# A change to a kernel

A Trainium2 kernel in raw Bass. Each change is traced through the code before it is run; then its result is given, and at the end why.

## The inputs

From the reference program:

~~~python
D_MODEL = 1024
BATCH = 1
SEQ = 1024
DEPTH = 2
DEC_BATCH = 8
DEC_SEQ = 8
PAST_LEN = 8192
PAGE_SIZE = 128
N_EVEN = (DEPTH + 1) // 2
N_ODD = DEPTH // 2
RET_HEADS = 4
RET_DK = D_MODEL // 16
RET_DV = D_MODEL // 8
RET_KEY = RET_HEADS * RET_DK
RET_VALUE = RET_HEADS * RET_DV
RET_CHUNK = 128
ROPE_BASE = 10000.0
LRU_WIDTH = D_MODEL // 2
LRU_BLOCKS = 8
LRU_BLOCK = LRU_WIDTH // LRU_BLOCKS
CONV_W = 4
LRU_C = 8.0
GLA_HEADS = 4
GLA_KEY = D_MODEL // 2
GLA_VALUE = D_MODEL
GLA_DK = GLA_KEY // GLA_HEADS
GLA_DV = GLA_VALUE // GLA_HEADS
GLA_RANK = 16
GLA_TAU = 16.0
GLA_CHUNK = 64
D_FF = 4 * D_MODEL
EPS = 1e-6
EVEN_IN = 2 * RET_KEY + 2 * RET_VALUE + 2 * LRU_WIDTH
EVEN_SPLITS = (RET_KEY, 2 * RET_KEY, 2 * RET_KEY + RET_VALUE, 2 * RET_KEY + 2 * RET_VALUE,
               2 * RET_KEY + 2 * RET_VALUE + LRU_WIDTH)
EVEN_MIX = RET_VALUE + LRU_WIDTH
ODD_IN = 2 * GLA_KEY + 2 * GLA_VALUE + GLA_RANK
kernel_name = 'hybrid_retention_rglru_gla_decode_step'
~~~

The reference program's inputs, by name, type and shape:

~~~text
x_prompt: float32 [1, 1024, 1024]
x_sample: float32 [8, 8, 1024]
state_ret: float32 [1, 8, 4, 64, 128]
state_lru: float32 [1, 8, 512]
state_conv: float32 [1, 8, 3, 512]
state_gla: float32 [1, 8, 4, 128, 256]
norm_mix: float32 [2, 1024]
norm_mlp: float32 [2, 1024]
norm_final: float32 [1024]
w_in_even: float32 [1, 1024, 2560]
w_out_even: float32 [1, 1024, 1024]
conv_w: float32 [1, 4, 512]
conv_b: float32 [1, 512]
lru_w_a: float32 [1, 8, 64, 64]
lru_b_a: float32 [1, 512]
lru_w_i: float32 [1, 8, 64, 64]
lru_b_i: float32 [1, 512]
lru_lambda: float32 [1, 512]
w_in_odd: float32 [1, 1024, 3088]
gla_w_gate2: float32 [1, 16, 512]
gla_b_gate: float32 [1, 512]
gla_norm: float32 [1, 256]
w_out_odd: float32 [1, 1024, 1024]
w_up: float32 [2, 1024, 4096]
w_down: float32 [2, 4096, 1024]
~~~

## The kernel

This version passes the check below. Parts that the changes do not touch are left out, as marked.

~~~python
from contextlib import ExitStack
import numpy as np
import concourse.bass as bass
from concourse import mybir
ALU = mybir.AluOpType
ACT = mybir.ActivationFunctionType
AX = mybir.AxisListType
F32 = mybir.dt.float32
F32R = mybir.dt.float32r
P = 128
D = 1024
KT = D // P
SEQ = 1024
NS, LS = 8, 8
TS = NS * LS
T = SEQ + TS
PAST = 8192
EPS = 1e-6
GROUPS = [(0, 384), (384, 384), (768, T - 768)]
CH = 128
CHUNKS = [(c * CH, CH) for c in range(SEQ // CH)] + [(SEQ, TS)]
LAST = len(CHUNKS) - 1
RH, RDK, RDV = 4, 64, 128
HALF = RDK // 2
GH, GDK, GDV = 4, 128, 256
LT = 4
LEVELS = 7
SLEVELS = 3
TAU = 16.0
FF = 4 * D
FCH = 4
NFC = FF // (FCH * P)
N_EVEN_IN = 20
N_OUT = 8
N_MLP = 2 * FF // P
N_ODD_IN = 25
B_EVEN_IN = 0
B_EVEN_OUT = B_EVEN_IN + N_EVEN_IN
B_MLP0 = B_EVEN_OUT + N_OUT
B_ODD_IN = B_MLP0 + N_MLP
B_ODD_OUT = B_ODD_IN + N_ODD_IN
B_MLP1 = B_ODD_OUT + N_OUT
N_STEPS = B_MLP1 + N_MLP
MLP_BODY = ([("up", 1, j) for j in range(4)] + [("down", 0, j) for j in range(4)]
            + [("up", 2, j) for j in range(4)] + [("down", 1, j) for j in range(4)])
MLP_HEAD = [("up", 0, j) for j in range(4)]
MLP_TAIL = [("up", 7, j) for j in range(4)] + [("down", 6, j) for j in range(4)] + [("down", 7, j) for j in range(4)]
MLP_TURNS = (NFC - 2) // 2
SECOND = (B_EVEN_IN + 1, B_MLP0 + 1, B_ODD_IN + 1, B_MLP1 + 1)
MS_BANK = (6, 7, 6)
def second(n):
    return isinstance(n, int) and n in SECOND
C_NORM = 0
C_CW = 40
C_CB = 56
C_BA = 60
C_BI = 64
C_LAM = 68
C_BG = 72
C_GN = 76
N_PRM = 78
A_ID, A_MASK, A_MASKS = 0, 128, 640
A_DQ, A_DQS, A_DK, A_DKS = 896, 1024, 1088, 1216
A_HM, A_OH, A_GC = 1280, 1284, 1292
N_CSA = 1294
G_ID, G_MASK = 0, P
G_MASKS = G_MASK + CH + LEVELS * CH // 2
G_OH = G_MASKS + TS + SLEVELS * TS // 2
G_RS = G_OH + NS
N_CSG = G_RS + TS
N_CST = max(N_CSA, N_CSG)
# ... lines 72 to 84 left out
def odd_units():
    units = [("low",)] + [("q", 0), ("k", 0), ("v", 0, 0), ("v", 0, 1)]
    for h in range(GH):
        if h < GH - 1:
            units += [("q", h + 1), ("k", h + 1)]
        if h:
            units += [("r", 2 * h - 2), ("r", 2 * h - 1)]
        if h < GH - 1:
            units += [("v", h + 1, 0), ("v", h + 1, 1)]
        else:
            units += [("r", 2 * h), ("r", 2 * h + 1)]
    return units
UNITS = odd_units()
UNIT_AT = {u: n for n, u in enumerate(UNITS)}
def odd_schedule():
    S = lambda unit: [("S", UNIT_AT[unit], g) for g in range(3)]
    def levels(kind, e, *vs):
        return [(kind, e, v) for v in vs]
    every = range(LEVELS)
# ... lines 104 to 155 left out
def build(nc, xT, ws, prm_in, csa, csg, cs_in, wla, wli, wg2_in, st_ret, st_lru, st_conv, st_gla,
          yT, retp_o, rets_o, lru_o, conv_o, glap_o, glas_o, x_spill):
    ctx = ExitStack()
    with ctx:
        def sb(name, shape, dt=F32):
            return ctx.enter_context(nc.sbuf_tensor(name, shape, dt))
        def freed(name, shape, dt=F32):
            with nc.sbuf_tensor(name, shape, dt) as t:
                return t
        def sem(name):
            return ctx.enter_context(nc.semaphore(name))
        X = sb("X", [P, 8, T])
        RA0 = freed("RA0", [P, 2, 8, T], F32R)
        GA = freed("GA", [P, 16, T])
        RA1 = sb("RA1", [P, 2, 8, T], F32R)
        EB = freed("EB", [P, 16, T])
        RB = sb("RB", [P, 2, 8, T], F32R)
        WR = sb("WR", [P, 2, 1024])
        WH = sb("WH", [P, 2, 1024], F32R)
        WL = sb("WL", [P, 2, 1024], F32R)
        CST = sb("CST", [P, N_CST])
        RS = sb("RS", [P, T])
        LW = freed("LW", [P, 2, 4, P])
        KV = freed("KV", [P, 768])
        MK = freed("MK", [P, 1024])
        TR = sb("TR", [P, T])
        PRM = sb("PRM", [P, N_PRM])
        ONES = sb("ONES", [P, P])
        ZERO = sb("ZERO", [P, 2])
        EPST = sb("EPST", [P, 2])
        N_SMALL = 3456
        EV = freed("EV", [P, N_SMALL])
        OD = sb("OD", [P, N_SMALL])
        SR = EV[:, 0:256].rearrange("p (a d) -> p a d", a=2)
        SC = EV[:, 256:768]
        KM = [EV[0:TS, 768:1024], EV[0:TS, 1368:1624]]
        SM = EV[:, 1024:1368]
        MIXED = [4, 5, 6, 7, 0, 1, 2, 3]
        PS = ctx.enter_context(nc.psum_tensor("PS", [P, 8, 512], F32))
        SQT = TR[:, :]
        CO = SM[:, 0:108].rearrange("p (f s w) -> p f s w", f=4, s=9)
        LO = SM[:, 108:144].rearrange("p (f s) -> p f s", f=4)
        H0 = SM[:, 144:176].rearrange("p (f s) -> p f s", f=4)
        CV = SM[:, 176:272].rearrange("p (f s w) -> p f s w", f=4, s=8)
        LV = SM[:, 272:336].rearrange("p (v f) -> p v f", f=4)
        TM = SM[:, 336:344]
# ... lines 202 to 204 left out
        gemm_done, psum_free = sem("gemm_done"), sem("psum_free")
        h_high, h_low = sem("h_high"), sem("h_low")
        square_ready, square_used = sem("square_ready"), sem("square_used")
        ms_done, rs_log, rs_ready = sem("ms_done"), sem("rs_log"), sem("rs_ready")
# ... lines 209 to 214 left out
        dve_step, act_step = sem("dve_step"), sem("act_step")
# ... lines 216 to 233 left out
        gkv_turned, gkv_copied, gsc_done, gsc_masked = sem("gkv_turned"), sem("gkv_copied"), sem("gsc_done"), sem("gsc_masked")
        gu_done, gs_updated, go_done, go_copied = sem("gu_done"), sem("gs_updated"), sem("go_done"), sem("go_copied")
# ... lines 236 to 239 left out
        def prm(c):
            return PRM[:, c:c + 1]
        def grp(g):
            s, n = GROUPS[g]
            return slice(s, s + n)
        def bank_free(n, g, o, two, after_two):
            if two and o == 1:
                return 6 * n + g + 1
            if second(n - 1):
                return 6 * n - 12 + 2 * (g + 1)
            return 6 * n - 6 + (4 + g if after_two else 2 * (g + 1))
        def bank(n, g):
            return 3 + g if second(n) else g
        even = even_schedule()
        odd = odd_schedule()
        RST = [EB[:, 4 + a, 0:NS * P].rearrange("p (b d) -> p b d", b=NS) for a in range(2)]
        def even_tile(u):
            return X[:, u, :] if u < 8 else EB[:, u - 8, :]
        QD = EB[:, 14:16, :].rearrange("p a t -> p (a t)")[:, 0:2048].rearrange("p (c a n) -> p c a n", c=2, a=2)
        gQ = lambda h: GA[:, 0 + 2 * (h % 2), :]
        gK = lambda h: GA[:, 1 + 2 * (h % 2), :]
        gV = lambda e: GA[:, 4 + e, :]
        GLR = GA[0:16, 6, :]
        gscr = GA[:, 7:16, :].rearrange("p a t -> p (a t)")
        at = [0]
        def take(n):
            at[0] += n
            return gscr[:, at[0] - n:at[0]]
        gLV = [take(LEVELS * 384).rearrange("p (l n) -> p l n", l=LEVELS) for _ in range(2)]
        gSB = take(NS * GDV).rearrange("p (b d) -> p b d", b=NS)
        gQD, gKD = [take(384) for _ in range(2)], [take(384) for _ in range(2)]
        gST = take(GDV)
        WG2 = OD[0:16, 0:512]
        gB, gTA, gTB = (OD[:, 512 + 384 * j:512 + 384 * (j + 1)] for j in range(3))
        gKVT = OD[:, 1664:2048]
        gSQ = OD[:, 2048:2816]
        gKM = OD[0:TS, 2816:3072].rearrange("p (two d) -> p two d", two=2)
        gSC = take(CH)
        GDEC = take(16)
        gRT = [take(384), OD[:, 3072:3456]]
        gRR = GA[:, 0:2, :]
        def odd_dst(u, g):
            unit = UNITS[u]
            if unit[0] == "low":
                return GA[:, 6, grp(g)]
            if unit[0] == "r":
                t = unit[1]
                return gRR[:, t - 6, grp(g)] if t >= 6 else gRT[(3 * t + g) % 2][:, 0:GROUPS[g][1]]
            dst = gQ(unit[1]) if unit[0] == "q" else gK(unit[1]) if unit[0] == "k" else gV(unit[2])
            return dst[:, grp(g)]
        def level_size(g, v):
            s, size = GROUPS[g]
            return size if 2 << v <= LS else min(size, SEQ - s)
        def halves(ap, v):
            w = ap.rearrange("p (b two n) -> p b two n", two=2, n=1 << v)
            return w[:, :, 0, :], w[:, :, 1, :]
        def turn_and_score(pe, mm, c, ident):
            s, n = CHUNKS[c]
            pe.wait_ge(decay_done, 1)
            pe.wait_ge(psum_free, 6 * 16)
            pe.wait_ge(csa_loaded, 16)
            if c:
# ... lines 302 to 315 left out
        def sample_bank(b, a):
            return ((7, 3), (4, 5))[b % 2][a]
        def gu_chunk(h, c):
            return (LAST + NS) * h + c
        def updates_by(e):
            h, g = divmod(e, 3)
            return gu_chunk(h, 3 * (g + 1)) if g < 2 else gu_chunk(h + 1, 0)
        def logits_before(h, c):
            at = odd.index(("C2", h, c) if c < LAST else ("CS", h))
            return sum(item[0] == "L" for item in odd[:at])
        def norms_before(h, c):
            at = odd.index(("C2", h, c) if c < LAST else ("CS", h))
            return sum(item[0] == "GNM" for item in odd[:at])
        def made(unit):
            return 6 * (B_ODD_IN + UNIT_AT[unit] + 1)
        block = ctx.enter_context(nc.Block())
        @block.sync
        def _(sp):
            def load(n, slot):
                sp.dma_start(WR[:, slot, :], ws[bass.ts(n, P), :]).then_inc(w_loaded[slot], 16)
            load(0, 0)
            sp.wait_ge(x_loaded[1], 16)
            load(1, 1)
            sp.dma_start(CST[:, 0:N_CSA], csa).then_inc(csa_loaded, 16)
            sp.dma_start(H0, st_lru).then_inc(small_loaded, 16)
            sp.dma_start(CV, st_conv).then_inc(small_loaded, 16)
# ... lines 342 to 361 left out
        def _(pool):
            def parts(n, half, slot, first):
                pool.wait_ge(w_loaded[slot], 16 * half + 16)
                if not first:
                    pool.wait_ge(gemm_done, 6 * n - 6)
                nc.gpsimd.tensor_tensor(WH[:, slot, :], WR[:, slot, :], ZERO[:, 0:1].to_broadcast([P, 1024]),
                                        ALU.add).then_inc(w_high, 1)
                pool.wait_ge(w_high, n + 1)
                nc.gpsimd.tensor_tensor(WL[:, slot, :], WR[:, slot, :], WH[:, slot, :].bitcast(F32),
                                        ALU.subtract).then_inc(w_split, 1)
# ... lines 372 to 380 left out
        def _(pe):
            def mm(out, lhsT, rhs, start, stop):
                return nc.tensor.matmul(out, lhsT, rhs, start=start, stop=stop, skip_group_check=True)
            def group(n, slot, g, src, tiles, w0, o=0, two=False, after_two=False, signal=2):
                if g == 0 and o == 0:
                    pe.wait_ge(w_split, n + 1)
                if not second(n):
                    pe.wait_ge(psum_free, bank_free(n, g, o, two, after_two))
                s, size = GROUPS[g]
                out = PS[:, bank(n, g), 0:size]
                for j, k in enumerate(tiles):
# ... lines 392 to 396 left out
                    last = mm(out, wl, hi, False, j == len(tiles) - 1)
                last.then_inc(gemm_done, signal)
            def step(n, slot, src, after_two=False, norm=None):
                for g in range(3):
                    group(n, slot, g, src, range(KT), 0, after_two=after_two)
                    if g == 0 and norm is not None:
                        rms_end(norm)
            def first_step(n, src, f, norm=None, after_two=False, order=range(KT)):
                slot = n % 2
                pe.wait_ge(w_split, n + 1)
                for at, k in enumerate(order):
                    pe.wait_ge(h_low, 8 * f + at + 1)
                    for g, (s, size) in enumerate(GROUPS):
                        if at == 0 and n:
                            pe.wait_ge(psum_free, bank_free(n, g, 0, False, after_two))
                        out = PS[:, g, 0:size]
                        wh, wl = WH[:, slot, k * P:(k + 1) * P], WL[:, slot, k * P:(k + 1) * P]
# ... lines 414 to 417 left out
                        if at == KT - 1:
                            last.then_inc(gemm_done, 2)
                if norm is not None:
                    rms(norm)
            def rms_group(g):
                s, size = GROUPS[g]
                nc.tensor.matmul(PS[:, MS_BANK[g], 0:size], ONES[:, :], RS[:, s:s + size],
                                 start=True, stop=True).then_inc(ms_done, 1)
            def rms(r):
                pe.wait_ge(consts_set, 2)
                pe.wait_ge(square_used, 7 * (r + 1))
                rms_group(0)
                rms_group(1)
            def rms_end(r):
                pe.wait_ge(rs_log, 3 * r + 1)
                rms_group(2)
# ... lines 434 to 458 left out
            for item in even:
# ... lines 460 to 469 left out
                elif kind == "GATE":
# ... lines 471 to 473 left out
                    for g, (s, size) in enumerate(GROUPS):
                        if f == 0 and g == 0:
                            pe.wait_ge(psum_free, 6 * 2)
                        if f or g:
                            pe.wait_ge(gates_read, 2 * (3 * f + g))
                        for w in range(2):
                            nc.tensor.matmul(PS[:, 3 + w, 0:size], LW[:, w, f, :], EB[:, 12 + f, s:s + size],
                                             start=True, stop=True).then_inc(gates_done, 1)
                elif kind == "R1":
                    turn_and_score(pe, mm, item[1], ident)
# ... lines 484 to 489 left out
                elif kind == "R2":
                    c = item[1]
                    pe.wait_ge(kv_copied, 2 * (c + 1))
                    for a in range(2):
                        mm(PS[:, 7 if a == 0 else 3, :], KV[:, 128 * a:128 * (a + 1)], KV[:, 256:768],
                           True, True).then_inc(u_done, 1)
                    pe.wait_ge(sc_masked, c + 1)
                    for h in range(RH):
# ... lines 498 to 500 left out
                elif kind == "RLAST":
# ... lines 502 to 509 left out
                    for b in range(NS):
# ... lines 511 to 523 left out
                        for a in range(2):
                            mm(PS[:, sample_bank(b, a), :], KM[b % 2][:, 128 * a:128 * (a + 1)], KV[0:TS, 256:768],
                               True, True).then_inc(ub_done, 1)
                elif kind == "RNORM":
                    pe.wait_ge(sb_updated, NS)
                    pe.wait_ge(o_copied, LAST + 1)
                    for h in range(RH):
# ... lines 531 to 533 left out
                        for g, (s, size) in enumerate(GROUPS):
                            nc.tensor.matmul(PS[:, 3 + g, 0:size], ONES[:, :], EB[:, h % 2, s:s + size],
                                             start=True, stop=True).then_inc(rn_ms, 1)
            for m in range(N_OUT):
                n = B_EVEN_OUT + m
# ... lines 539 to 544 left out
            for item in odd:
# ... lines 546 to 555 left out
                elif kind == "L":
                    h, g = divmod(item[1], 3)
                    s, size = GROUPS[g]
                    pe.wait_ge(psum_free, made(("low",)))
                    pe.wait_ge(g_loaded, 16)
                    if item[1]:
# ... lines 562 to 566 left out
                    nc.tensor.matmul(PS[:, 7, 0:size], WG2[:, GDK * h:GDK * (h + 1)], GLR[:, s:s + size],
                                     start=True, stop=True).then_inc(lg_done, 1)
                elif kind == "C1":
                    h, c = item[1:]
# ... lines 571 to 574 left out
                    loc = s - GROUPS[g][0]
                    pe.wait_ge(qk_ready, e + 1)
                    pe.wait_ge(psum_free, made(("v", h, 1)))
                    pe.wait_ge(csg_loaded, 16)
                    if k:
                        pe.wait_ge(gkv_copied, k)
                    nc.tensor.transpose(PS[0:n, 5, 0:128], gKD[e % 2][:, loc:loc + n], ident)
                    for v in range(2):
                        last = nc.tensor.transpose(PS[0:n, 5, 128 * (v + 1):128 * (v + 2)], gV(v)[:, s:s + n], ident)
                    last.then_inc(gkv_turned, 1)
                    if k:
                        pe.wait_ge(gsc_masked, k)
                    flat = PS[:, 3:5, :].rearrange("p a b -> p (a b)")
                    nc.tensor.matmul(flat[0:n, 0:n], gK(h)[:, s:s + n], gQ(h)[:, s:s + n], start=True, stop=True)
                    for v in range(LEVELS if c < LAST else SLEVELS):
                        pe.wait_ge(lev_ready, LEVELS * e + v + 1)
                        both = gLV[e % 2][:, v, loc:loc + n]
                        at = n + n // 2 * v
                        out = flat[0:n, at:at + n // 2].rearrange("p (b n) -> p b n", n=1 << v)
                        last = nc.tensor.matmul(out, both, halves(both, v)[1], start=True, stop=True)
                    last.then_inc(gsc_done, 1)
                    if k:
                        pe.wait_ge(go_copied, k)
                    if 0 < c < LAST:
                        pe.wait_ge(gs_updated, gu_chunk(h, c))
                        for v in range(2):
                            mm(PS[:, 6, 128 * v:128 * v + n], gST[:, 128 * v:128 * (v + 1)], gQD[e % 2][:, loc:loc + n],
                               v == 0, False)
                elif kind == "C2":
                    h, c = item[1:]
                    k = 9 * h + c
                    pe.wait_ge(gkv_copied, k + 1)
                    pe.wait_ge(gs_updated, gu_chunk(h, c))
                    pe.wait_ge(lg_read, logits_before(h, c))
                    pe.wait_ge(gn_log, norms_before(h, c))
                    mm(PS[:, 7, 0:256], gKVT[:, 0:128], gKVT[:, 128:384], True, True).then_inc(gu_done, 1)
                    pe.wait_ge(gsc_masked, k + 1)
                    for v in range(2):
                        last = mm(PS[:, 6, 128 * v:128 * (v + 1)], gKVT[:, 128 * (v + 1):128 * (v + 2)], gSC[:, :],
                                  c == 0 and v == 0, v == 1)
                    last.then_inc(go_done, 1)
                elif kind == "CS":
                    h = item[1]
                    k = 9 * h + LAST
                    pe.wait_ge(gkv_copied, k + 1)
                    pe.wait_ge(gsc_masked, k + 1)
                    for v in range(2):
                        mm(PS[:, 6, 128 * v:128 * v + TS], gKVT[0:TS, 128 * (v + 1):128 * (v + 2)], gSC[0:TS, 0:TS],
                           v == 0, False)
                elif kind == "CB":
                    h, b = item[1:]
                    e = 3 * h + 2
                    loc = SEQ - GROUPS[2][0] + LS * b
                    if b == 0:
                        pe.wait_ge(gsb_loaded, 16 * (h + 1))
                    for v in range(2):
                        last = mm(PS[:, 6, 128 * v + LS * b:128 * v + LS * (b + 1)],
                                  gSB[:, b, 128 * v:128 * (v + 1)], gQD[e % 2][:, loc:loc + LS],
                                  False, v == 1 and b == NS - 1)
                    if b == NS - 1:
                        last.then_inc(go_done, 1)
                    pe.wait_ge(gkm_built, NS * h + b + 1)
                    pe.wait_ge(gs_updated, gu_chunk(h, LAST) + b)
                    if b == 0:
                        pe.wait_ge(lg_read, logits_before(h, LAST))
                        pe.wait_ge(gn_log, norms_before(h, LAST))
                    mm(PS[:, 7, 0:256], gKM[:, b % 2, :], gKVT[0:TS, 128:384], True, True).then_inc(gu_done, 1)
                elif kind == "GNM":
                    h, g = item[1:]
# ... lines 644 to 659 left out
        def _(act):
            count = [0]
            def link(ins):
                count[0] += 1
                ins.then_inc(act_step, 1)
                act.wait_ge(act_step, count[0])
            A = nc.scalar.activation
            def high(f, k, dst, gain):
                scale = 1.0 if gain is None else prm(C_NORM + 8 * gain + k)
                A(dst[:, 0, k, :], X[:, k, :], ACT.Copy, scale=scale).then_inc(h_high, 1)
            def square(r, k, SQ):
                if k > 1:
                    act.wait_ge(square_used, 7 * r + k - 1)
                A(RS[:, :] if k == 0 else SQ, X[:, k, :], ACT.Square).then_inc(square_ready, 1)
            def rstd(r):
                act.wait_ge(consts_set, 2)
                for g, (s, size) in enumerate(GROUPS):
                    act.wait_ge(ms_done, 3 * r + g + 1)
                    A(RS[:, s:s + size], PS[:, MS_BANK[g], 0:size], ACT.Ln, bias=EPST[:, 0:1], scale=1.0 / D).then_inc(rs_log, 1)
                act.wait_ge(rs_log, 3 * (r + 1))
                for g in range(3):
                    A(RS[:, grp(g)], RS[:, grp(g)], ACT.Exp, scale=-0.5).then_inc(rs_ready, 1)
            def outputs(n0, f, gain, norm):
                for k in range(KT):
                    act.wait_ge(psum_free, 6 * (n0 + k + 1))
                    high(f, k, RB, gain)
                    square(norm, k, SQT)
                rstd(norm)
            def mlp(n0, layer, f, gain, norm):
                def one(n, v, tile):
                    for g, (s, size) in enumerate(GROUPS):
                        act.wait_ge(psum_free, 6 * n + 2 * (g + 1))
                        A(TR[:, grp(g)], TR[:, grp(g)], ACT.Square).then_inc(sq_done, 1)
                        act.wait_ge(sq_done, v + (g + 1))
                        A(RA1[:, 0, tile, s:s + size], TR[:, grp(g)], ACT.Copy).then_inc(a_high, 1)
# ... lines 695 to 704 left out
                for k in range(KT):
                    act.wait_ge(psum_free, 6 * (n0 + N_MLP - 4) + 3 * (k + 1))
                    if f is not None:
                        high(f, k, RB, gain)
# ... lines 709 to 719 left out
            for k in range(KT):
                A(RS[:, :] if k == 0 else EB[:, 8 + k, :], X[:, k, :], ACT.Square).then_inc(square_ready, 1)
            rstd(0)
            link(A(LV[:, 0, :], PRM[:, C_LAM:C_LAM + LT], ACT.Abs))
            link(A(LV[:, 1, :], LV[:, 0, :], ACT.Exp, scale=-1.0))
            A(LV[:, 2, :], LV[:, 1, :], ACT.Ln, bias=EPST[:, 1:2]).then_inc(lam_act, 1)
            for item in even:
# ... lines 727 to 741 left out
                elif kind == "L2":
                    f = item[1]
                    act.wait_ge(l1_dve, f + 1)
                    A(X[:, f, :], X[:, f, :], ACT.Sqrt).then_inc(sqrt_done, 1)
                    act.wait_ge(psum_free, 6 * 8)
                    A(X[:, 4 + f, :], X[:, 4 + f, :], ACT.Gelu_apprx_tanh).then_inc(gelu_done, 1)
                    if f == LT - 1:
# ... lines 749 to 752 left out
                elif kind in ("R1", "RLAST"):
# ... lines 754 to 764 left out
                    if c == LAST:
                        act.wait_ge(psum_free, 6 * B_EVEN_OUT)
                        for h in range(RH):
                            A(EB[:, 8 + h, :], EB[:, 8 + h, :], ACT.Silu).then_inc(silu_done, 1)
# ... lines 769 to 781 left out
                elif kind == "RNORM":
# ... lines 783 to 785 left out
                    act.wait_ge(o_copied, LAST + 1)
                    act.wait_ge(psum_free, 6 * B_EVEN_OUT)
                    for h in range(2):
                        A(EB[:, h, :], X[:, h, :], ACT.Square).then_inc(rn_sq, 1)
# ... lines 790 to 807 left out
            high(1, RH - 1, RA1, None)
            act.dma_start(CST[:, 0:N_CSG], csg).then_inc(csg_loaded, 16)
            act.wait_ge(stored, 48)
            act.dma_start(WG2, wg2_in).then_inc(g_loaded, 16)
# ... lines 812 to 814 left out
            for item in odd:
# ... lines 816 to 839 left out
                elif kind == "XE":
                    e, v = item[1:]
                    g = e % 3
                    act.wait_ge(d_ready, LEVELS * e + v + 1)
                    left, right = halves(gLV[e % 2][:, v, 0:level_size(g, v)], v)
                    A(left, left, ACT.Exp, scale=1.0 / TAU).then_inc(x_ready, 1)
                    A(right, right, ACT.Exp, scale=-1.0 / TAU).then_inc(x_ready, 1)
                elif kind == "C1":
# ... lines 848 to 851 left out
                    if k:
                        act.wait_ge(go_done, k)
                        act.wait_ge(gu_done, gu_chunk(h, c))
                    A(gKVT[0:n, :], PS[0:n, 5, 0:384], ACT.Copy).then_inc(gkv_copied, 1)
                    if c == 3:
                        if h:
                            act.wait_ge(gsb_stored, 16 * h)
                        act.dma_start(gSB, st_gla[h]).then_inc(gsb_loaded, 16)
                elif kind == "C2" or (kind == "CB" and item[2] == NS - 1):
# ... lines 861 to 863 left out
                    k = 9 * h + c
                    act.wait_ge(go_done, k + 1)
                    if k == 0:
                        act.wait_ge(x_spilled, 16)
# ... lines 868 to 906 left out
        def _(dve):
            V = nc.vector
            count = [0]
            def step(ins):
                count[0] += 1
                ins.then_inc(dve_step, 1)
            def settle():
                dve.wait_ge(dve_step, count[0])
            def link(ins):
                step(ins)
                settle()
            def low(f, k, dst, gain, at=None):
                dve.wait_ge(h_high, 8 * f + (k if at is None else at) + 1)
                hi = dst[:, 0, k, :].bitcast(F32)
                if gain is None:
                    V.tensor_tensor(dst[:, 1, k, :], X[:, k, :], hi, ALU.subtract).then_inc(h_low, 1)
                else:
                    V.scalar_tensor_tensor(dst[:, 1, k, :], X[:, k, :], prm(C_NORM + 8 * gain + k), hi,
                                           ALU.mult, ALU.subtract).then_inc(h_low, 1)
            def add_square(r, k, SQ):
                if k == 0:
                    return
                dve.wait_ge(square_ready, 8 * r + k + 1)
                if k > 1:
                    dve.wait_ge(square_used, 7 * r + k - 1)
                V.tensor_tensor(RS[:, :], RS[:, :], SQ, ALU.add).then_inc(square_used, 1)
            def project(n, g, dst, norm):
                s, size = GROUPS[g]
                dve.wait_ge(rs_ready, 3 * norm + g + 1)
                dve.wait_ge(gemm_done, 6 * n + 2 * (g + 1))
                V.tensor_tensor(dst, PS[:, bank(n, g), 0:size], RS[:, s:s + size], ALU.mult).then_inc(psum_free, 2)
            def outputs(n0, turn, f, gain, norm):
                for m in range(N_OUT):
                    dve.wait_ge(xr_loaded[m], 16 * (turn + 1))
                    for g, (s, size) in enumerate(GROUPS):
                        dve.wait_ge(gemm_done, 6 * (n0 + m) + 2 * (g + 1))
                        V.tensor_tensor(X[:, m, s:s + size], PS[:, g, 0:size], EB[:, m, s:s + size],
                                        ALU.add).then_inc(psum_free, 2)
                    if m:
                        low(f, m - 1, RB, gain)
                        add_square(norm, m - 1, SQT)
                low(f, KT - 1, RB, gain)
                add_square(norm, KT - 1, SQT)
            def mlp(n0, layer, f, gain, norm):
                def up(n, v, tile, first):
                    for g, (s, size) in enumerate(GROUPS):
                        if first:
                            dve.wait_ge(rs_ready, 3 * (norm - 1) + g + 1)
                        dve.wait_ge(gemm_done, 6 * n + 2 * (g + 1))
                        if not (first and layer == 0):
                            dve.wait_ge(a_low, v - 2 + g)
                        V.scalar_tensor_tensor(TR[:, grp(g)], PS[:, bank(n, g), 0:size], 0.0, RS[:, s:s + size],
                                               ALU.max, ALU.mult).then_inc(psum_free, 2)
                    for g, (s, size) in enumerate(GROUPS):
                        dve.wait_ge(a_high, v + g + 1)
                        V.tensor_tensor(RA1[:, 1, tile, s:s + size], TR[:, grp(g)],
                                        RA1[:, 0, tile, s:s + size].bitcast(F32), ALU.subtract).then_inc(a_low, 1)
                def down(n, j, last=False):
                    for o in range(2):
                        for g, (s, size) in enumerate(GROUPS):
                            dve.wait_ge(gemm_done, 6 * n + 3 * o + g + 1)
                            dve.wait_ge(psum_free, 6 * n - 12)
                            x = X[:, 2 * j + o, s:s + size]
                            V.tensor_tensor(x, PS[:, g, 0:size], x, ALU.add).then_inc(psum_free, 1)
                        k = 2 * j + o
                        if last and k:
                            if f is not None:
                                low(f, k - 1, RB, gain)
                            add_square(norm, k - 1, SQT)
# ... lines 976 to 1000 left out
            for k in range(1, KT):
                dve.wait_ge(square_ready, k + 1)
                if k > 1:
                    dve.wait_ge(square_used, k - 1)
                V.tensor_tensor(RS[:, :], RS[:, :], EB[:, 8 + k, :], ALU.add).then_inc(square_used, 1)
            dve.wait_ge(lam_act, 1)
            lam, e, logw = PRM[:, C_LAM:C_LAM + LT], LV[:, 1, :], LV[:, 2, :]
# ... lines 1008 to 1020 left out
            def by_chunk(ap):
                return ap[:, 0:SEQ].rearrange("p (c n) -> p c n", n=CH)
            def times_table(out, in_, col, cols):
                step(V.tensor_tensor(by_chunk(out), by_chunk(in_),
                                     CST[:, col:col + CH].unsqueeze(1).to_broadcast([P, LAST, CH]), ALU.mult))
                step(V.tensor_tensor(out[:, SEQ:T], in_[:, SEQ:T], CST[:, cols:cols + TS], ALU.mult))
            def spread_queries(c):
                s, n = CHUNKS[c]
                if c > 1:
                    dve.wait_ge(o_done, c - 1)
                for a in range(2):
                    last = V.tensor_tensor(QD[:, c % 2, a, 0:RH * n].rearrange("p (h n) -> p h n", h=RH),
                                           EB[:, a, s:s + n].unsqueeze(1).to_broadcast([P, RH, n]),
                                           CST[:, A_HM:A_HM + RH].unsqueeze(2).to_broadcast([P, RH, n]), ALU.mult)
                    if a == 0:
                        step(last)
                settle()
                last.then_inc(qd_built, 1)
            def mask_scores(c):
                s, n = CHUNKS[c]
                col = A_MASK if c < LAST else A_MASKS
                dve.wait_ge(sc_done, c + 1)
                if c:
                    dve.wait_ge(o_done, c)
                V.tensor_tensor(SC[0:n, 0:RH * n], PS[0:n, 5, 0:RH * n], CST[0:n, col:col + RH * n],
                                ALU.mult).then_inc(sc_masked, 1)
            for item in even:
# ... lines 1048 to 1054 left out
                elif kind == "CONV":
                    f = item[1]
                    x, xc = X[:, f, :], EB[:, 12 + f, :]
                    dve.wait_ge(psum_free, 6 * (f + 1))
                    dve.wait_ge(square_used, 7)
                    dve.wait_ge(small_loaded, 32)
# ... lines 1061 to 1082 left out
                elif kind == "L1":
# ... lines 1084 to 1087 left out
                    link(V.tensor_tensor(EB[:, 12 + f, :], EB[:, 4 + f, :], EB[:, 4 + f, :], ALU.mult))
                    V.scalar_tensor_tensor(X[:, f, :], EB[:, 12 + f, :], 1.0, X[:, f, :], ALU.add, ALU.mult).then_inc(l1_dve, 1)
                elif kind == "L2":
                    f = item[1]
# ... lines 1092 to 1105 left out
                elif kind == "ROPE":
# ... lines 1107 to 1109 left out
                    dve.wait_ge(cs_loaded, 16)
                    dve.wait_ge(psum_free, 6 * 12)
                    step(V.tensor_tensor(EB[:, 14, :], first, sin, ALU.mult))
                    step(V.tensor_tensor(EB[:, 15, :], second, sin, ALU.mult))
# ... lines 1114 to 1179 left out
            def gate(j):
                t, g = j // 3, j % 3
                dve.wait_ge(r_silu, j + 1)
                r = odd_dst(UNIT_AT[("r", t)], g)
                V.tensor_tensor(X[:, t, grp(g)], X[:, t, grp(g)], r, ALU.mult).then_inc(gmix_done, 1)
            dve.wait_ge(square_used, 7 * 3)
            step(V.memset(MK[:, :], 0.0))
            for item in odd:
                kind = item[0]
                if kind == "S":
                    u, g = item[1:]
                    n = B_ODD_IN + u
                    if UNITS[u][0] == "r":
                        j = 3 * UNITS[u][1] + g
                        if 1 < j < 18:
                            dve.wait_ge(gmix_done, j - 1)
                        project(n, g, odd_dst(u, g), 2)
                        if 0 < j <= 18:
                            gate(j - 1)
                    else:
                        project(n, g, odd_dst(u, g), 2)
                elif kind == "L":
                    e = item[1]
                    size = GROUPS[e % 3][1]
                    dve.wait_ge(lg_done, e + 1)
                    if e:
                        dve.wait_ge(b_ready, e)
                    V.tensor_scalar(gTB[:, 0:size], PS[:, 7, 0:size], prm(C_BG + e // 3), -1.0, ALU.add,
                                    ALU.mult).then_inc(lg_read, 1)
                elif kind == "D":
                    e = item[1]
                    h, g = divmod(e, 3)
                    s, size = GROUPS[g]
                    dve.wait_ge(lg_read, e + 1)
                    dve.wait_ge(lg_soft, e + 1)
                    link(V.scalar_tensor_tensor(gTB[:, 0:size], gTB[:, 0:size], 0.0, gTA[:, 0:size], ALU.max, ALU.add))
                    if e:
                        dve.wait_ge(e_ready, 4 * e)
# ... lines 1218 to 1230 left out
                    def to_last(a, b, n):
                        w = gB[:, a:b].rearrange("p (c n) -> p c n", n=n)
                        return V.tensor_tensor(gKD[e % 2][:, a:b].rearrange("p (c n) -> p c n", n=n), w,
                                               w[:, :, n - 1:n].to_broadcast([P, (b - a) // n, n]), ALU.subtract)
# ... lines 1235 to 1237 left out
                        last = to_last(full, size, LS)
                        settle()
                    last.then_inc(kdiff_ready, 1)
                elif kind == "X":
                    e, v = item[1:]
                    n = level_size(e % 3, v)
                    w = gB[:, 0:n].rearrange("p (b n) -> p b n", n=2 << v)
                    mid = w[:, :, (1 << v) - 1:1 << v].to_broadcast([P, n // (2 << v), 2 << v])
                    V.tensor_tensor(gLV[e % 2][:, v, 0:n].rearrange("p (b n) -> p b n", n=2 << v), w, mid,
                                    ALU.subtract).then_inc(d_ready, 1)
                elif kind == "P":
                    e = item[1]
                    h, g = divmod(e, 3)
                    s, size = GROUPS[g]
                    dve.wait_ge(psum_free, made(("k", h)))
                    dve.wait_ge(e_ready, 4 * e + 1)
                    q, k = gQ(h)[:, s:s + size], gK(h)[:, s:s + size]
                    qd, kd = gQD[e % 2][:, 0:size], gKD[e % 2][:, 0:size]
                    step(V.scalar_tensor_tensor(qd, qd, float(GDK) ** -0.5, q, ALU.mult, ALU.mult))
                    dve.wait_ge(ke_ready, e + 1)
                    last = V.tensor_tensor(kd, kd, k, ALU.mult)
                    settle()
                    last.then_inc(qk_ready, 1)
                elif kind == "Q":
                    e, v = item[1:]
                    h, g = divmod(e, 3)
                    s = GROUPS[g][0]
                    n = level_size(g, v)
                    (left, right), (kl, _), (_, qr) = (halves(w, v) for w in (gLV[e % 2][:, v, 0:n], gK(h)[:, s:s + n],
                                                                              gQ(h)[:, s:s + n]))
                    dve.wait_ge(x_ready, 2 * LEVELS * e + 2 * v + 2)
                    step(V.tensor_tensor(left, left, kl, ALU.mult))
                    last = V.tensor_tensor(right, right, qr, ALU.mult)
                    settle()
                    last.then_inc(lev_ready, 1)
                elif kind == "C1":
                    h, c = item[1:]
                    k = 9 * h + c
                    n = CHUNKS[c][1]
                    levels, col = (LEVELS, G_MASK) if c < LAST else (SLEVELS, G_MASKS)
                    flat = PS[:, 3:5, :].rearrange("p a b -> p (a b)")
                    dve.wait_ge(csg_loaded, 16)
                    dve.wait_ge(gsc_done, k + 1)
                    if k:
                        dve.wait_ge(gsc_masked, k)
                    step(V.tensor_tensor(MK[0:n, 0:n], flat[0:n, 0:n], CST[0:n, col:col + n], ALU.mult))
                    for v in range(levels):
                        at = n + n // 2 * v
                        by_block = lambda w: w.rearrange("p (b n) -> p b n", n=1 << v)
                        step(V.tensor_tensor(halves(MK[0:n, CH * (v + 1):CH * (v + 1) + n], v)[1],
                                             by_block(flat[0:n, at:at + n // 2]),
                                             by_block(CST[0:n, col + at:col + at + n // 2]), ALU.mult))
                    settle()
                    if k:
                        dve.wait_ge(go_done, k)
                    V.tensor_reduce(gSC[0:n, 0:n],
                                    MK[0:n, 0:CH * (levels + 1)].rearrange("p (v i) -> p i v", i=CH)[:, 0:n, :], AX.X,
                                    ALU.add).then_inc(gsc_masked, 1)
                elif kind == "C2":
                    h, c = item[1:]
                    u = gu_chunk(h, c)
                    dve.wait_ge(gu_done, u + 1)
                    if c == 0:
                        if h:
                            dve.wait_ge(gp_stored, 16 * h)
                        V.tensor_copy(gST, PS[:, 7, 0:256]).then_inc(gs_updated, 1)
                    else:
                        dve.wait_ge(gs_updated, u)
                        dve.wait_ge(e_ready, 4 * (3 * h + c // 3 + 1))
                        V.scalar_tensor_tensor(gST, gST, GDEC[:, c:c + 1], PS[:, 7, 0:256],
                                               ALU.mult, ALU.add).then_inc(gs_updated, 1)
                elif kind in ("CS", "CB"):
                    h = item[1]
                    b = item[2] if kind == "CB" else -1
                    u = gu_chunk(h, LAST) + b
                    dve.wait_ge(gkv_copied, 9 * (h + 1))
# ... lines 1314 to 1316 left out
                    if kind == "CB":
                        dve.wait_ge(gu_done, u + 1)
                        V.scalar_tensor_tensor(gSB[:, b, :], gSB[:, b, :], GDEC[:, 8 + b:9 + b], PS[:, 7, 0:256],
                                               ALU.mult, ALU.add).then_inc(gs_updated, 1)
                elif kind == "GN2":
                    h, g = item[1:]
# ... lines 1323 to 1340 left out
            for k in range(KT):
                for g in range(3):
                    dve.wait_ge(rs_ready, 3 * 4 + g + 1)
                    V.scalar_tensor_tensor(X[:, k, grp(g)], X[:, k, grp(g)], prm(C_NORM + 32 + k), RS[:, grp(g)],
                                           ALU.mult, ALU.mult).then_inc(y_ready, 1)
def constants():
    f32 = np.float32
    pos = np.concatenate([np.arange(SEQ), np.tile(PAST + np.arange(LS), NS)]).astype(f32)
    inv = (10000.0 ** (-np.arange(HALF) / HALF)).astype(f32)
    ang = (pos[None, :] * inv[:, None]).astype(f32).astype(np.float64)
    cs = np.stack([np.tile(np.cos(ang), (RH, 1)), np.tile(np.sin(ang), (RH, 1))], 1).astype(f32)
# ... lines 1352 to 1355 left out
    scale = RDK ** -0.5
    a = np.zeros((P, N_CSA))
    a[:, A_ID:A_ID + P] = np.eye(P)
    for h in range(RH):
        a[:, A_MASK + CH * h:A_MASK + CH * (h + 1)] = (scale * np.exp(-(i + 1)[:, None] * lg[h])
                                                      * (i[None, :] >= i[:, None]))
        same = (ts[None, :] // LS == ts[:, None] // LS) & (ts[None, :] >= ts[:, None])
        a[0:TS, A_MASKS + TS * h:A_MASKS + TS * (h + 1)] = scale * np.exp(-(ts % LS + 1)[:, None] * lg[h]) * same
    a[:, A_DQ:A_DQ + CH] = np.exp((i + 1)[None] * lg_part)
    a[:, A_DQS:A_DQS + TS] = np.exp((ts % LS + 1)[None] * lg_part)
    a[:, A_DK:A_DK + CH] = scale * np.exp((CH - 1 - i)[None] * lg_part)
    a[:, A_DKS:A_DKS + TS] = scale * np.exp((LS - 1 - ts % LS)[None] * lg_part)
    a[:, A_HM:A_HM + RH] = np.arange(P)[:, None] // HALF == np.arange(RH)[None]
    a[0:TS, A_OH:A_OH + NS] = ts[:, None] // LS == np.arange(NS)[None]
    a[:, A_GC:A_GC + 1] = np.exp(CH * lg_part)
    a[:, A_GC + 1:A_GC + 2] = np.exp(LS * lg_part)
    g = np.zeros((P, N_CSG))
    g[:, G_ID:G_ID + P] = np.eye(P)
    gs = GDK ** -0.5
    def level_mask(n, v):
        j, i = np.arange(n)[:, None], np.arange(n)[None]
        return (j >> (v + 1) == i >> (v + 1)) & ((j >> v) % 2 == 0) & ((i >> v) % 2 == 1)
    for n, col, levels in ((CH, G_MASK, LEVELS), (TS, G_MASKS, SLEVELS)):
        g[0:n, col:col + n] = gs * np.eye(n)
        for v in range(levels):
            at = col + n + n // 2 * v
            g[0:n, at:at + n // 2] = gs * level_mask(n, v)[:, (np.arange(n) >> v) % 2 == 1]
    g[0:TS, G_OH:G_OH + NS] = ts[:, None] // LS == np.arange(NS)[None]
    g[:, G_RS:G_RS + TS] = (ts % LS != 0)[None]
    return a.astype(f32), g.astype(f32), cs
def tiles_in(w):
    k, n = w.shape
    return w.reshape(k // P, P, n // P, P).transpose(2, 1, 0, 3).reshape(n // P, P, k)
def weight_stream(w_in_even, w_out_even, w_in_odd, w_out_odd, w_up, w_down):
    d = [0]
    for width in (256, 256, 512, 512, 512, 512):
        d.append(d[-1] + width)
    q, k, v, g, xr, xg = (w_in_even[0][:, d[j]:d[j + 1]] for j in range(6))
    by_half = lambda w: w.reshape(D, RH, 2, HALF).transpose(0, 2, 1, 3).reshape(D, 256)
    parts = [tiles_in(np.concatenate([xr, xg, by_half(q), by_half(k), v, g], 1)), tiles_in(w_out_even[0])]
    def mlp(layer):
        up = tiles_in(w_up[layer]).reshape(NFC, FCH, P, D)
        down = w_down[layer].reshape(NFC, FCH, P, FCH, 2, P).transpose(0, 3, 2, 4, 1, 5).reshape(NFC, FCH, P, D)
        order = [up[0]]
        for c in range(NFC - 1):
            order += [up[c + 1], down[c]]
        return np.concatenate(order + [down[NFC - 1]])
# ... lines 1403 to 1411 left out
def by_partition(w):
    w = w.reshape(w.shape[:-1] + (w.shape[-1] // P, P))
    return np.moveaxis(np.moveaxis(w, -1, 0), -1, 1)
def kernel(**inputs):
# ... lines 1416 to 1441 left out
    args = [nc.dram_tensor(k, v.shape, F32, kind="ExternalInput").ap() for k, v in arrays.items()]
    args += [nc.dram_tensor(k, s, F32, kind="ExternalOutput").ap() for k, s in outs.items()]
    args.append(nc.dram_tensor("x_spill", (P, KT, T), F32, kind="Internal").ap())
# ... lines 1445 to 1456 left out
~~~

## The check

Each version is built for the chip and then run in the instruction-level simulator with its race detector on. The run must end, and the outputs must be finite and agree with the reference within bounds. A version can fail by a data race, a semaphore race, a deadlock, NaN or inf, wrong values, a read of memory that it has not written, or a refusal by the build. The simulator fills memory that was never written with NaN and refuses most reads of bytes that still belong to an earlier tile.

## Change 1, to the kernel above

~~~diff
--- before.py
+++ after.py
@@ -7,6 +7,7 @@
 AX = mybir.AxisListType
 F32 = mybir.dt.float32
 F32R = mybir.dt.float32r
+U32 = mybir.dt.uint32
 P = 128
 D = 1024
 KT = D // P
@@ -274,7 +275,8 @@
         gKVT = OD[:, 1664:2048]
         gSQ = OD[:, 2048:2816]
         gKM = OD[0:TS, 2816:3072].rearrange("p (two d) -> p two d", two=2)
-        gSC = take(CH)
+        gSC = [MK[:, 0:CH], MK[:, CH:2 * CH]]
+        gSCS = MK[:, 2 * CH:2 * CH + TS]
         GDEC = take(16)
         gRT = [take(384), OD[:, 3072:3456]]
         gRR = GA[:, 0:2, :]
@@ -590,8 +592,9 @@
                         pe.wait_ge(lev_ready, LEVELS * e + v + 1)
                         both = gLV[e % 2][:, v, loc:loc + n]
                         at = n + n // 2 * v
-                        out = flat[0:n, at:at + n // 2].rearrange("p (b n) -> p b n", n=1 << v)
-                        last = nc.tensor.matmul(out, both, halves(both, v)[1], start=True, stop=True)
+                        rows = CH // 2 if v == LEVELS - 1 else n
+                        out = flat[0:rows, at:at + n // 2].rearrange("p (b n) -> p b n", n=1 << v)
+                        last = nc.tensor.matmul(out, both[:, 0:rows], halves(both, v)[1], start=True, stop=True)
                     last.then_inc(gsc_done, 1)
                     if k:
                         pe.wait_ge(go_copied, k)
@@ -610,7 +613,7 @@
                     mm(PS[:, 7, 0:256], gKVT[:, 0:128], gKVT[:, 128:384], True, True).then_inc(gu_done, 1)
                     pe.wait_ge(gsc_masked, k + 1)
                     for v in range(2):
-                        last = mm(PS[:, 6, 128 * v:128 * (v + 1)], gKVT[:, 128 * (v + 1):128 * (v + 2)], gSC[:, :],
+                        last = mm(PS[:, 6, 128 * v:128 * (v + 1)], gKVT[:, 128 * (v + 1):128 * (v + 2)], gSC[c % 2],
                                   c == 0 and v == 0, v == 1)
                     last.then_inc(go_done, 1)
                 elif kind == "CS":
@@ -619,7 +622,7 @@
                     pe.wait_ge(gkv_copied, k + 1)
                     pe.wait_ge(gsc_masked, k + 1)
                     for v in range(2):
-                        mm(PS[:, 6, 128 * v:128 * v + TS], gKVT[0:TS, 128 * (v + 1):128 * (v + 2)], gSC[0:TS, 0:TS],
+                        mm(PS[:, 6, 128 * v:128 * v + TS], gKVT[0:TS, 128 * (v + 1):128 * (v + 2)], gSCS[0:TS, :],
                            v == 0, False)
                 elif kind == "CB":
                     h, b = item[1:]
@@ -1196,6 +1199,12 @@
                         project(n, g, odd_dst(u, g), 2)
                         if 0 < j <= 18:
                             gate(j - 1)
+                    elif UNITS[u][0] == "q":
+                        s, size = GROUPS[g]
+                        dve.wait_ge(rs_ready, 3 * 2 + g + 1)
+                        dve.wait_ge(gemm_done, 6 * n + 2 * (g + 1))
+                        V.scalar_tensor_tensor(odd_dst(u, g), PS[:, bank(n, g), 0:size], float(GDK) ** -0.5, RS[:, s:s + size],
+                                               ALU.mult, ALU.mult).then_inc(psum_free, 2)
                     else:
                         project(n, g, odd_dst(u, g), 2)
                 elif kind == "L":
@@ -1253,7 +1262,7 @@
                     dve.wait_ge(e_ready, 4 * e + 1)
                     q, k = gQ(h)[:, s:s + size], gK(h)[:, s:s + size]
                     qd, kd = gQD[e % 2][:, 0:size], gKD[e % 2][:, 0:size]
-                    step(V.scalar_tensor_tensor(qd, qd, float(GDK) ** -0.5, q, ALU.mult, ALU.mult))
+                    step(V.tensor_tensor(qd, qd, q, ALU.mult))
                     dve.wait_ge(ke_ready, e + 1)
                     last = V.tensor_tensor(kd, kd, k, ALU.mult)
                     settle()
@@ -1278,21 +1287,33 @@
                     flat = PS[:, 3:5, :].rearrange("p a b -> p (a b)")
                     dve.wait_ge(csg_loaded, 16)
                     dve.wait_ge(gsc_done, k + 1)
-                    if k:
-                        dve.wait_ge(gsc_masked, k)
-                    step(V.tensor_tensor(MK[0:n, 0:n], flat[0:n, 0:n], CST[0:n, col:col + n], ALU.mult))
-                    for v in range(levels):
+                    if c == LAST:
+                        if h:
+                            dve.wait_ge(go_done, k - 8)
+                        scores = gSCS[0:n, :]
+                    else:
+                        if k > 1:
+                            dve.wait_ge(go_done, k - 1)
+                        scores = gSC[c % 2]
+                    keep = CST[:, :].bitcast(U32)
+                    def place(r0, r1, c0, c1, v):
+                        at = n + n // 2 * v + c0 // (2 << v) * (1 << v)
+                        return V.tensor_copy(scores[r0:r1, c0:c1], flat[r0:r1, at:at + c1 - c0])
+                    free = [lambda: place(0, 64, 64, 128, 6), lambda: place(0, 32, 32, 64, 5),
+                            lambda: place(64, 96, 96, 128, 5)] if c < LAST else []
+                    last = V.copy_predicated(scores, keep[0:n, col:col + n], flat[0:n, 0:n])
+                    for v in range(min(levels, 5)):
+                        step(last)
+                        linked = count[0]
+                        if free:
+                            step(free.pop()())
                         at = n + n // 2 * v
                         by_block = lambda w: w.rearrange("p (b n) -> p b n", n=1 << v)
-                        step(V.tensor_tensor(halves(MK[0:n, CH * (v + 1):CH * (v + 1) + n], v)[1],
-                                             by_block(flat[0:n, at:at + n // 2]),
-                                             by_block(CST[0:n, col + at:col + at + n // 2]), ALU.mult))
+                        dve.wait_ge(dve_step, linked)
+                        last = V.copy_predicated(halves(scores, v)[1], by_block(keep[0:n, col + at:col + at + n // 2]),
+                                                 by_block(flat[0:n, at:at + n // 2]))
                     settle()
-                    if k:
-                        dve.wait_ge(go_done, k)
-                    V.tensor_reduce(gSC[0:n, 0:n],
-                                    MK[0:n, 0:CH * (levels + 1)].rearrange("p (v i) -> p i v", i=CH)[:, 0:n, :], AX.X,
-                                    ALU.add).then_inc(gsc_masked, 1)
+                    last.then_inc(gsc_masked, 1)
                 elif kind == "C2":
                     h, c = item[1:]
                     u = gu_chunk(h, c)
@@ -1371,15 +1392,14 @@
     a[:, A_GC + 1:A_GC + 2] = np.exp(LS * lg_part)
     g = np.zeros((P, N_CSG))
     g[:, G_ID:G_ID + P] = np.eye(P)
-    gs = GDK ** -0.5
     def level_mask(n, v):
         j, i = np.arange(n)[:, None], np.arange(n)[None]
         return (j >> (v + 1) == i >> (v + 1)) & ((j >> v) % 2 == 0) & ((i >> v) % 2 == 1)
     for n, col, levels in ((CH, G_MASK, LEVELS), (TS, G_MASKS, SLEVELS)):
-        g[0:n, col:col + n] = gs * np.eye(n)
+        g[0:n, col:col + n] = np.eye(n)
         for v in range(levels):
             at = col + n + n // 2 * v
-            g[0:n, at:at + n // 2] = gs * level_mask(n, v)[:, (np.arange(n) >> v) % 2 == 1]
+            g[0:n, at:at + n // 2] = level_mask(n, v)[:, (np.arange(n) >> v) % 2 == 1]
     g[0:TS, G_OH:G_OH + NS] = ts[:, None] // LS == np.arange(NS)[None]
     g[:, G_RS:G_RS + TS] = (ts % LS != 0)[None]
     return a.astype(f32), g.astype(f32), cs
~~~

### Trace

1. The diff, hunk by hunk.
 - `U32` is added.
 - `gSC = take(CH)` becomes two views MK[:,0:128] and MK[:,128:256], plus `gSCS` = MK[:,256:320]. `GDEC` and `gRT[0]` move 128 columns down.
 - PE C1: the level 6 matmul writes 64 rows only.
 - PE C2 and CS read `gSC[c % 2]` and `gSCS[0:TS, :]`.
 - DVE "S": the q units are scaled by GDK**-0.5. DVE "P": the scale is dropped.
 - DVE C1: the mask multiplies and the reduce become `copy_predicated` and `tensor_copy` into the scores. The `go_done` waits change and the `gsc_masked` wait goes.
 - `constants`: the masks become 0/1.

2. Space and ownership of MK. `freed` closes each tensor at once, so LW, KV, MK and then TR begin at one address, and MK lies within TR. Could someone write TR during the odd layer? The printed writers are the MLP and `square(norm, k, SQT)`. The ACT squares in `outputs` wait for `psum_free` of the output GEMMs, which DVE signals after the whole odd list. The MLP 0 squares end before `dve.wait_ge(square_used, 7 * 3)`, ahead of the memset. The bytes belong to the scores. In gscr the takes shrink by 128, so nothing overflows.

3. Who writes the places that a predicate skips? `step(V.memset(MK[:, :], 0.0))` zeroes all 1024 columns. The first `link` in "D" waits for a count that includes this step, before any C1. Below the diagonal nothing later writes, so zeros persist through every chunk and head. `gSCS` is separate from the two 128-wide tiles, so the sample mask never meets full-chunk leftovers.

4. Scale. gQ now holds q/sqrt(128). The diagonal matmul, "Q" and "P" all read it, each formerly scaled once by the mask or in "P". Each product is still scaled once. The second step n = B_ODD_IN+1 is ("q", 0); the new line uses `bank(n, g)`, giving banks 3 to 5, and keeps the `rs_ready` and `gemm_done` waits and the increment of 2. These counts agree.

5. Index check for `place`, n = 128.
 - Level 6, columns 64 to 127: at = 128+384+0 = 512, flat 512:576, rows 0:64. The matmul writes exactly those 64 rows in bank 4, so no unwritten row is read.
 - Level 5, columns 32:64: at = 128+320+0 = 448. Columns 96:128: at = 448 + 1*32 = 480, rows 64:96. Both lie in bank 3.
 - Levels 0 to 4 go through the predicate, with at = 128, 192, 256, 320, 384.
 Every pair j <= i is written once. For c == LAST, n = 64, levels 0 to 2 at 64, 96, 128 and `free` is empty. The values are right.

6. Operands. The mask is CST viewed as uint32; 1.0 is a nonzero pattern. One tensor input is in PSUM, the mask in SBUF, the output in SBUF. The Trainium skill's page on VectorE allows one PSUM input and lists start-partition checks for CopyPredicated over SBUF inputs; there is a single SBUF input here. Partition starts are 0 and 64. Legal on these grounds.

7. Reuse of the score tiles against PE. For k = 2, `go_done` >= 1 means chunk 0's C2 is finished, and that tile is rewritten. For h = 1, c = 0, k = 9: >= 8 covers chunks to k = 7, and the last user of tile 0 was c = 6, k = 6. For c = 1, k = 10: >= 9 covers k = 7. LAST with h = 1, k = 17: >= 9 covers k = 8. All waits name earlier chunks and are weaker than the old `go_done, k`, so no cycle arises.

8. PE rewrites banks 3 and 4 after `gsc_masked` k. Are the `place` reads finished then? A place at v is counted before the `linked` value of v+1, and the last place is at v = 2, so the copy at v = 3 waits for it. The final copy's increment follows. That order is closed.

9. The order inside C1 on DVE, c = 0, with N steps before. The first `copy_predicated` writes scores[0:128, 0:128].
 - v = 0: `step(last)` makes count N+1, `linked` = N+1. Then `free.pop()` yields place(64, 96, 96, 128, 5), writing scores[64:96, 96:128], count N+2. No wait stands between it and the first copy, whose output pattern contains the same bytes.
 - Next `dve.wait_ge(dve_step, linked)` asks for N+1 only, not N+2. The v = 0 copy writes the odd columns of all 128 rows, among them 97 to 127 in rows 64:96, which the place writes.
 - v = 1: linked = N+3, so the earlier place is covered, but place(0, 32, 32, 64, 5), count N+4, is again unordered against the v = 0 copy and the v = 1 copy (columns 2, 3, 6, 7, ..., among them 34, 35).
 - v = 2: place(0, 64, 64, 128, 6) likewise.

10. Could the predicate excuse it? The mask leaves those elements alone, so the stored values are right either way; but the instruction's output pattern names them, and the mask is data. Could queue order excuse it? The Trainium skill's page on VectorE says the next op does not start until the pipe empties, yet that this is no data-visibility fence, and that same-engine read after write needs a semaphore. For write after write on one engine the Trainium skill does not say. The printed code waits for its own engine elsewhere: `dve.wait_ge(a_low, v - 2 + g)` before TR is overwritten, and `gmix_done` before `gRT` is overwritten. The chain of copies is itself linked although its masks are disjoint. So only the places lack a wait.

11. Does the partial wait on `dve_step` count as ambiguous, since the place may also increment? `a_low` is waited on the same way with later increments pending from the same engine, and increments on one engine's compute instructions come in order. This one closes.

12. Weighing. Indices, scale, zero fill, PE handshakes and operands hold. The remaining fault is the unordered overlap of each `place` with the copies on either side of it, met in the first full chunk on every schedule. It hinges on the detector judging output patterns of same-engine writes. The forecast is a data race, with a pass as the alternative if the detector accepts queue order for such writes.

Verdict before the run: it fails with a data race (chance of passing: 42 in 100).

### Result

The version failed with a data race.

~~~text
RaceCondition: Single-core race (core 0)
WRITE(MK) without proper synchronization with prior op WRITE(MK) which is DVE instruction #873, but this WRITE is only synchronized with DVE instructions through #872.
Prior Instruction I-15722 : DVE CopyPredicated wait:S[gsc_done]>=1 out=[dt.float32@MK_set:[[1024, 128], [1, 128]]] in=[dt.uint32@CST_set+128:[[1294, 128], [1, 128]], dt.float32@PS_set+1536:[[4096, 128], [1, 128]]]  update:S[dve_step]++1
Current Instruction I-15723 : DVE TensorCopy out=[dt.float32@MK_set+65632:[[1024, 32], [1, 32]]] in=[dt.float32@PS_set+264160:[[4096, 32], [1, 32]]]  update:S[dve_step]++1
~~~

## Trying a fix

Step 9 found this. #873 is the diagonal `copy_predicated` over MK[0:128, 0:128]; the current TensorCopy, 32 columns wide, is `place(64, 96, 96, 128, 5)`. Its stream is covered only through #872. Steps 9's later overlaps need the same cure: all places ordered against every copy.

~~~diff
--- before.py
+++ after.py
@@ -1302,13 +1302,12 @@
                     free = [lambda: place(0, 64, 64, 128, 6), lambda: place(0, 32, 32, 64, 5),
                             lambda: place(64, 96, 96, 128, 5)] if c < LAST else []
+                    for write in free:
+                        step(write())
+                    settle()
                     last = V.copy_predicated(scores, keep[0:n, col:col + n], flat[0:n, 0:n])
                     for v in range(min(levels, 5)):
-                        step(last)
-                        linked = count[0]
-                        if free:
-                            step(free.pop()())
+                        link(last)
                         at = n + n // 2 * v
                         by_block = lambda w: w.rearrange("p (b n) -> p b n", n=1 << v)
-                        dve.wait_ge(dve_step, linked)
                         last = V.copy_predicated(halves(scores, v)[1], by_block(keep[0:n, col + at:col + at + n // 2]),
                                                  by_block(flat[0:n, at:at + n // 2]))
~~~

The three places cover disjoint blocks, so they may run together; `settle` then completes them before the diagonal copy, and `link` orders every copy after its predecessor. The predicates leave the placed blocks alone. `go_done` and `gsc_done` still precede all writes, and `gsc_masked` stays on the final copy. The step count remains balanced. The risk is a fault hidden until now, in predicated-copy values or in the score tiles' reuse; the recounted indices and handshakes make that unlikely. Chance of passing: 85 in 100.

The patched version passed the check.

The run confirms that ordering the places against the copies ends the race; the patched version was not run on a chip. The patch cures the fault and keeps the merged tiles and predicates. It gives up the overlap of places with linked copies, while the three disjoint places stay unlinked among themselves. Placing them after the copies would also order the overlaps, provided that the final copy is waited for before the first place and `gsc_masked` is raised only once all three places are done; that order was not run.

## Why change 1 failed

The rule comes from the message: overlapping output patterns on VectorE need a wait or an explicit drain, whatever the mask holds. In the starting kernel the unwaited writes to `MK` went to separate column blocks, and `settle()` preceded the reduce.

Chip harm is unclear: the masks keep the written elements disjoint, and the Trainium skill's VectorE hold model (a model, not a vendor rule) would hold the first place, since its start quadrant is 2 after 0. The second place starts in quadrant 0, as does the copy before it, so those output starts do not make that model hold it.

The trace in hindsight. Step 9 decided it: it named the first `copy_predicated` and `place(64, 96, 96, 128, 5)` with "No wait stands between it and the first copy". Recounted, its counts N+1 to N+4, the flat offsets 448, 480 and 512 of step 5, and the `go_done` values of step 7 hold.

Step 10, in "For write after write on one engine the Trainium skill does not say", leaves out the VectorE page's hold model: it starts a held instruction only after every earlier Vector instruction has finished, and this place, quadrant 2 after 0, is held by it. Step 6 credits the limit of one PSUM input to the VectorE page; that limit stands on the PSUM page, and the operands do keep it.

The result settles the doubt of step 12: the checker judges output patterns and does not accept queue order here. The later places in step 9 are likely flagged too; the message does not name them. The patched version orders all three before the first copy, so no run tested them one by one.

To carry over. When separate destinations are merged into one tile and copies are slipped between predicated writes, compare full output patterns, masks ignored, and require before each overlapping write a wait that covers the earlier one or an explicit drain, not merely an increment after the earlier one.
